# Two transformer blocks: mixed attention, token mixers, gated FFN, 256 tokens

A Trainium2 kernel in Tile, and a series of changes to it. Each change is traced through the code, then its result is given.

The kernel runs its weight products as a list of units. `run_units` fetches weights into `raw` slots by DMA, splits them into `hi` and `lo` F32R tiles, and two units later calls the unit's `fn`, which accumulates three TensorE matmuls per k-slice in PSUM. The other work (transposes, attention, norms) is written as generators held in the lists `self.fast` and `self.slow`; `run_units` calls `self.pump()` after each unit, and `need` finishes a lane up to a named task. Product banks come from `mm` (`psM`, four slots), except those of the `w_branch` products, which like the smaller results come from `bank` (`psA`, three slots, and `psX`, one, which passes to `mm` after `to_five`). Per-token statistics lie in columns of `self.stat`, and `rpow` on GpSimd turns them into the scales in `self.rs`. Tile places every semaphore from the order in which the code writes the instructions.

## The inputs

The reference program's inputs, by name, type and shape:

~~~text
x: float32 [1, 256, 2048]
norm_w: float32 [1, 2048]
w_in: float32 [1, 2048, 17492]
fox_b_f: float32 [1, 4]
diff_lq1: float32 [1, 64]
diff_lk1: float32 [1, 64]
diff_lq2: float32 [1, 64]
diff_lk2: float32 [1, 64]
diff_subln_w: float32 [1, 128]
w_branch: float32 [1, 4, 512, 2048]
w_out: float32 [1, 2048, 2048]
rel_bias: float32 [32, 12]
final_norm_w: float32 [2048]
p_2: float32 [1, 1, 256, 256]
norm_mix_g_2: float32 [1, 2048]
w_in_2: float32 [1, 2048, 4096]
sgu_ln_g_2: float32 [1, 4, 128]
sgu_ln_b_2: float32 [1, 4, 128]
sgu_w_2: float32 [1, 4, 128, 128]
sgu_b_2: float32 [1, 4, 128]
sc_conv_w_2: float32 [1, 3, 512]
cf_conv_w_2: float32 [1, 31, 512]
cf_conv_b_2: float32 [1, 512]
cf_ln_g_2: float32 [1, 512]
cf_ln_b_2: float32 [1, 512]
pool_w_2: float32 [1, 4, 128, 128]
pool_scale_2: float32 [1, 512]
w_out_2: float32 [1, 2048, 2048]
norm_ffn_g_2: float32 [1, 2048]
w_gate_2: float32 [1, 2048, 5632]
w_up_2: float32 [1, 2048, 5632]
w_down_2: float32 [1, 5632, 2048]
norm_ple_g_2: float32 [1, 2048]
w_ple_gate_2: float32 [1, 2048, 2048]
w_ple_proj_2: float32 [1, 256, 2048]
final_norm_g_2: float32 [2048]
~~~

## The kernel

This version passes the check below. Parts that the changes do not touch are left out, as marked.

~~~python
import math
from contextlib import ExitStack
import numpy as np
import concourse.bass as bass
import concourse.tile as tile
from concourse import mybir
F32 = mybir.dt.float32
F32R = mybir.dt.float32r
AF = mybir.ActivationFunctionType
ALU = mybir.AluOpType
AX = mybir.AxisListType
PSUM = bass.MemoryType.PSUM
DRAM = bass.MemoryType.DRAM
P = 128
T = 256
D = 2048
KD = D // P
NB = 4
BW = 512
FF = 5632
CH = 512
NBUCKET = 32
EPS = 1e-6
NEG = -1.0e30
TAKEN = -3.0e38
TOPK = 64
START = ((1,), (1,), (1, 1), (2, 2), (2, 2), (2, 2))
NRAW = 3
NWIDE = 2
NHL = 3
POOL_WINDOWS = (2, 4, 8, 16)
LAMBDA_INIT = 0.8 - 0.6 * math.exp(-0.3 * 0)
C_Z, C_GATE, C_DSA, C_IQ, C_IK = 0, 2048, 10240, 11776, 12800
C_FOX, C_FF, C_DIFF, C_DIL = 12880, 14416, 14420, 15956
# ... lines 35 to 72 left out
COLS = (
# ... lines 74 to 76 left out
TILED = ("w_out", "w_in_2", "w_out_2", "w_gate_2", "w_up_2", "w_down_2", "w_ple_gate_2", "w_ple_proj_2")
NSMALL = 84
NCOL = sum(n for _, n in COLS)
# ... lines 80 to 101 left out
class Task:
    def __init__(self, gen, lane):
        self.gen, self.lane, self.done = gen, lane, False
    def step(self):
# ... lines 106 to 110 left out
    def finish(self):
        while not self.done:
            self.step()
FFN_PLAN = dict(
# ... lines 115 to 119 left out
GATE_PLAN = dict(
# ... lines 121 to 131 left out
class Unit:
    def __init__(self, src, nk, ncols, fn, load=None):
        self.nk, self.ncols, self.fn = nk, ncols, fn
        self.load = load or Load(src, nk, ncols)
# ... lines 136 to 141 left out
class Kernel:
    def __init__(self, tc, a):
# ... lines 144 to 146 left out
        self.units = []
    def add(self, gen, slow=False, name=None):
        lane = self.slow if slow else self.fast
        t = Task(gen, lane)
        lane.append(t)
        if name is not None:
            self.named[name] = t
        return t
# ... lines 155 to 164 left out
    def need(self, name):
        t = self.named[name]
        while not t.done:
            f = t.lane[0]
            f.finish()
            t.lane.remove(f)
    def gemm(self, w, kts, lhs, evac, fresh=None, need=None, sizes=(4,), add=True, bank=None):
        groups, i = [], 0
        while i < len(kts):
# ... lines 174 to 197 left out
        return units
    def product(self, ps, lhs, k, m, hi, lo, first, last):
        nc, (xh, xl), ts = self.nc, lhs, slice(m * P, m * P + P)
        nc.tensor.matmul(ps, xh[:, k, ts], lo, start=first, stop=False)
        nc.tensor.matmul(ps, xh[:, k, ts], hi, start=False, stop=False)
        nc.tensor.matmul(ps, xl[:, k, ts], hi, start=False, stop=last)
    def plan_loads(self):
        items = self.units
        for i, u in enumerate(items):
            for x in u.loads:
                x.need, x.unit = i, u
            u.load.last = i
            for pair in u.before + u.after:
                for x in pair:
# ... lines 212 to 215 left out
        for x in loads:
            x.slot = min(range(NRAW), key=lambda n: free[n])
            x.after = free[x.slot]
            for u, v in windows:
                if u < x.need and x.last < v:
                    n = min(range(NRAW, NRAW + NWIDE), key=lambda n: free[n])
                    if max(free[n], u) < x.after:
# ... lines 223 to 226 left out
    def run_units(self):
        nc, total = self.nc, len(self.units)
        loads, hl = self.plan_loads(), {}
        def fetch(j):
            while loads and loads[0].after <= j:
                x = loads.pop(0)
                pool = self.pw if x.slot < NRAW else self.pS
                t = pool.tile([P, 4 * CH], F32, tag=f"raw{x.slot}", name="raw", bufs=1)
                x.v = t[:, : x.nk * x.ncols].rearrange("p (k n) -> p k n", k=x.nk)
                k = 0
                for n in x.unit.parts if x.unit.load is x else [x.nk]:
                    if x.unit.load is x:
                        x.unit.beside(k, k + n)
                    nc.sync.dma_start(out=x.v[:, k : k + n, :], in_=x.src[:, k : k + n, :])
                    k += n
        def plus(pairs):
            for x, y in pairs:
                nc.vector.tensor_tensor(out=x.flat(), in0=x.flat(), in1=y.flat(), op=ALU.add)
        fetch(-1)
        for j in range(total + NHL - 1):
            q = j - (NHL - 1)
            late = j < total and self.units[j].late
            if late:
                self.units[q].fn(*hl.pop(q))
            if j < total:
                u = self.units[j]
                c = u.nk * u.ncols
                hi = self.pw.tile([P, 4 * CH], F32R, tag="hi", name="hi", bufs=NHL)
                lo = self.pw.tile([P, 4 * CH], F32R, tag="lo", name="lo", bufs=NHL)
                plus(u.before)
                vv = u.load.flat()
                k = 0
                for n in u.parts:
# ... lines 260 to 266 left out
            if q >= 0:
                if not late:
                    self.units[q].fn(*hl.pop(q))
                self.pump()
            fetch(j)
    def pair_units(self, wl, wr, lhs, forms, evac_l, evac_r, need=None):
# ... lines 273 to 275 left out
        b11, b12, b21, b22 = (Load(src(w, r), 4, CH) for r in range(2) for w in (wl, wr))
        def product(key, x, hi, lo, first):
            xh, xl = x
            for k in range(4):
# ... lines 280 to 283 left out
        def bank(key):
            st[key] = self.mm()
        def keep(key, src, scale):
            st[key] = self.pS.tile([P, CH], F32, tag="sn", name="sn", bufs=4)
# ... lines 288 to 295 left out
        def p5(hi, lo):
# ... lines 297 to 300 left out
            keep("s5", "c", 1.0)
        def p6(hi, lo):
            product("b", forms()["F6"], hi, lo, False)
            keep("s2", "b", -1.0)
# ... lines 305 to 319 left out
            def fn(hi, lo):
                for m, key in enumerate(keys):
                    product(key, block(r, m), hi, lo, False)
                if then is not None:
                    then()
# ... lines 325 to 374 left out
    def forms_of(self, lhs, out):
        nc = self.nc
        hi, lo = lhs
        f = self.pS.tile([P, 4, 2, 4, P], F32R, tag="forms", name="forms")
        for n, key in enumerate(("F5", "F6", "F3", "F7")):
            out[key] = (f[:, n, 0], f[:, n, 1])
        for k in (0, 2):
            x = []
            for r in range(2):
                t = self.pS.tile([P, CH], F32, tag="sn", name="fx", bufs=4).rearrange("p (k t) -> p k t", k=2)
# ... lines 385 to 387 left out
            s = [self.pS.tile([P, CH], F32, tag="sn", name="fs", bufs=4).rearrange("p (f k t) -> p f k t", f=2, k=2) for _ in range(2)]
# ... lines 389 to 400 left out
    def bank(self):
        self.nat += 1
        pool = self.psX if not self.five and self.nat % 4 == 0 else self.psA
        return pool.tile([P, CH], F32, tag="mm" if pool is self.psX else "at", name="at")
    def transpose(self, out, in_):
        self.nc.tensor.transpose(out, in_, self.ident[: in_.shape[0], : in_.shape[0]])
    def rpow(self, out, s, n):
        nc = self.nc
        k = s.shape[-1]
        nc.gpsimd.tensor_scalar(out=out, in0=s, scalar1=1.0 / n, scalar2=EPS, op0=ALU.mult, op1=ALU.add)
        nc.gpsimd.tensor_tensor(out=out, in0=out, in1=self.mhalf[:, :k], op=ALU.pow)
    def split_ps(self, dst, k0, bank, n, scale=None):
        nc = self.nc
        hi, lo = dst
# ... lines 415 to 426 left out
    def split_sb(self, dst, k0, src, n):
# ... lines 428 to 431 left out
        nc.vector.tensor_tensor(out=l, in0=src, in1=h.bitcast(F32), op=ALU.subtract)
    def turn(self, src, nblk, k0, dst, scale=None):
        for b0 in range(0, nblk, 2):
            bank = self.bank()
# ... lines 436 to 451 left out
    def build(self):
        tc, nc, a = self.tc, self.nc, self.a
        with ExitStack() as es:
            es.enter_context(tc.manual_schedule())
            pc = es.enter_context(tc.tile_pool(name="pc", bufs=1))
            self.pw = es.enter_context(tc.tile_pool(name="pw", bufs=3))
            self.pA = es.enter_context(tc.tile_pool(name="pA", bufs=1))
            self.pst = es.enter_context(tc.tile_pool(name="pst", bufs=1))
            self.psM = es.enter_context(tc.tile_pool(name="psM", bufs=4, space=PSUM))
            self.psX = es.enter_context(tc.tile_pool(name="psX", bufs=1, space=PSUM))
            self.psA = es.enter_context(tc.tile_pool(name="psA", bufs=3, space=PSUM))
            self.five = False
            self.nat = self.nmm = 0
            self.pd = es.enter_context(tc.tile_pool(name="pd", bufs=1, space=DRAM))
            self.left = ExitStack()
            self.py = self.left.enter_context(tc.tile_pool(name="py", bufs=1))
            self.left1 = ExitStack()
            self.p1 = self.left1.enter_context(tc.tile_pool(name="p1", bufs=1))
            self.right = ExitStack()
            self.mhalf = pc.tile([P, 8], F32, name="mhalf")
            nc.gpsimd.memset(self.mhalf, -0.5)
            self.stat = self.pst.tile([P, 64], F32, name="stat")
            self.rs = self.pst.tile([P, 32], F32, name="rs")
            nc.scalar.copy(out=self.stat[:, 0:8], in_=self.mhalf)
            self.cols = pc.tile([P, NCOL], F32, name="cols")
            nc.scalar.dma_start(out=self.cols, in_=a["l_cols"])
            self.ident = pc.tile([P, P], F32, name="ident")
            nc.gpsimd.dma_start(out=self.ident, in_=a["c_ident"])
            self.ones = pc.tile([P, 1], F32, name="ones")
            nc.gpsimd.memset(self.ones, 1.0)
            self.o512 = pc.tile([P, P], F32, name="o512")
            nc.gpsimd.memset(self.o512, 1.0 / 512.0)
            self.col, r = {}, 0
            for name, n in COLS:
                self.col[name] = r
                r += n
            self.y = self.py.tile([P, 2, D], F32, name="y")
            self.first_block_units()
            self.second_block_units()
            self.start()
            self.bias_setup()
            self.run_units()
            self.left.close()
            self.right.close()
    def mm(self):
        self.nmm += self.five
        pool = self.psX if self.five and self.nmm % 5 == 0 else self.psM
        return pool.tile([P, CH], F32, tag="mm", name="mm")
    def to_five(self):
        self.five, self.nmm = True, 0
    def start(self):
# ... lines 503 to 506 left out
        gain = self.wcol("norm_w")
        def load(k0, k1):
            nc.sync.dma_start(out=raw[:, k0:k1, :], in_=a["l_xT"][:, k0:k1, :])
        def split(k0, k1):
            for k in range(k0, k1):
                nc.scalar.activation(out=hi[:, k, :], in_=raw[:, k, :], func=AF.Copy, scale=gain(k))
                nc.vector.scalar_tensor_tensor(
                    out=lo[:, k, :], in0=raw[:, k, :], scalar=gain(k), in1=hi[:, k, :].bitcast(F32), op0=ALU.mult, op1=ALU.subtract
                )
        k = 0
        for parts, u in zip(START, self.units):
            u.parts = parts
            u.beside = lambda k0, k1, k=k: load(k + k0, k + k1)
            u.pre = lambda k0, k1, k=k: split(k + k0, k + k1)
            k += u.nk
        assert k == KD
        n = len(START)
        def stats():
            for _ in range(n - 4):
                yield
            part = p1.tile([P, 3, T], F32, name="part")
            for i, (k0, k1) in enumerate(((0, 6), (6, 12), (12, 16))):
                sq = p1.tile([P, 4, 384], F32, tag=("L", "C", "eT")[i], name="sq", bufs=1).rearrange("p s u -> p (s u)")[:, : (k1 - k0) * T]
                nc.scalar.activation(out=sq, in_=raw[:, k0:k1, :].rearrange("p k t -> p (k t)"), func=AF.Square)
                nc.vector.tensor_reduce(out=part[:, i, :], in_=sq.rearrange("p (k t) -> p t k", t=T), axis=AX.X, op=ALU.add)
                yield
            bank = self.bank()
            for m in range(2):
                for i in range(3):
                    nc.tensor.matmul(bank[:, m : m + 1], part[:, i, m * P : m * P + P], self.ones, start=i == 0, stop=i == 2)
            nc.vector.tensor_copy(out=self.stat[:, 8:10], in_=bank[:, 0:2])
            self.rpow(self.rs[:, 0:2], self.stat[:, 8:10], D)
        self.add(stats(), name="stats")
    def r0(self, m):
        return self.rs[:, m : m + 1]
    def bias_setup(self):
        nc, a, p1 = self.nc, self.a, self.p1
        oh = p1.tile([P, 384], F32, name="oh")
        nc.gpsimd.dma_start(out=oh, in_=a["c_oh"])
        tab = p1.tile([P, 12], F32, name="tab")
# ... lines 547 to 549 left out
        self.mneg = p1.tile([P, 384], F32, name="mneg")
        self.upper = p1.tile([P, 2, T], F32, name="upper")
        self.bf = p1.tile([P, 4], F32, name="bf")
        self.lamv = p1.tile([P, 4, 64], F32, name="lamv")
        self.subln = p1.tile([P, P], F32, name="subln")
        self.bias = p1.tile([P, 12, T], F32, name="bias")
        dr0 = self.pd.tile([12, 384], F32, name="toep0")
        dr = self.pd.tile([P, 12 * 384], F32, name="toep")
        def gen():
            for _ in range(len(START) + 1):
                yield
            bank = self.bank()
            nc.tensor.matmul(bank[:12, :384], tab, oh, start=True, stop=True)
            row = p1.tile([P, 384], F32, tag="rel", name="row", bufs=2)
            nc.vector.tensor_copy(out=row[:12, :], in_=bank[:12, :384])
            nc.gpsimd.dma_start(out=dr0, in_=row[:12, :])
            nc.gpsimd.dma_start(out=self.mneg, in_=a["c_mneg"])
            one = dr0[0:1, :]
            nc.gpsimd.dma_start(out=dr, in_=bass.AP(tensor=one.tensor, offset=one.offset, ap=[[0, P], [1, 12 * 384]]))
            base = dr[0:1, :]
            for g in range(3):
                src = bass.AP(tensor=base.tensor, offset=base.offset + g * 1536 + 127, ap=[[12 * 384 - 1, P], [384, 4], [1, T]])
                nc.gpsimd.dma_start(out=self.bias[:, g * 4 : g * 4 + 4, :], in_=src)
            nc.gpsimd.dma_start(out=self.upper, in_=a["c_upper"])
            nc.gpsimd.dma_start(out=self.bf, in_=a["fox_b_f"].to_broadcast([P, 4]))
            for i, n in enumerate(("diff_lq1", "diff_lk1", "diff_lq2", "diff_lk2")):
                nc.gpsimd.dma_start(out=self.lamv[:, i, :], in_=a[n].to_broadcast([P, 64]))
            nc.gpsimd.dma_start(out=self.subln, in_=a["diff_subln_w"].to_broadcast([P, P]))
        self.add(gen(), slow=True)
    def softmax4(self, q, k, scale, bias0, bias1, op):
        nc, p1 = self.nc, self.p1
        L = p1.tile([P, 4, 384], F32, tag="L", name="L", bufs=1)
        nm = p1.tile([P, 8], F32, tag="nm", name="nm", bufs=2)
        sm = p1.tile([P, 8], F32, tag="sm", name="sm", bufs=2)
# ... lines 584 to 605 left out
    def weigh(self, slots, v, vh, out):
        nc, p1 = self.nc, self.p1
        L, n = self.L, len(slots)
        eT = p1.tile([P, 4, 384], F32, tag="eT", name="eT", bufs=1).rearrange("p a b -> p (a b)").rearrange("p (j s t) -> p j s t", j=3, s=4)
# ... lines 610 to 620 left out
        for m in range(2):
            bank = self.bank()
            for i, h in enumerate(vh):
                o = bank[:, i * P : i * P + P]
                if m == 0:
                    nc.tensor.matmul(o, eT[:, 0, i, :], v[:, 0, h * P : h * P + P], start=True, stop=True)
                else:
                    nc.tensor.matmul(o, eT[:, 1, i, :], v[:, 0, h * P : h * P + P], start=True, stop=False)
                    nc.tensor.matmul(o, eT[:, 2, i, :], v[:, 1, h * P : h * P + P], start=False, stop=True)
# ... lines 630 to 639 left out
    def first_block_units(self):
        nc, a = self.nc, self.a
        def w(c):
            skip = 0 if c < C_FOX else C_FOX - C_IK if c < C_FF else C_FOX - C_IK + C_DIFF - C_FF
            return a["t_w_in"][(c - skip) // CH]
        kx = [(k, k) for k in range(KD)]
        xl = lambda: self.xT
        p1 = self.p1
        st = self.st1 = {}
        st["kz"] = p1.tile([P, 2, T], F32, name="kz")
        nc.gpsimd.memset(st["kz"], 0.0)
        def tok_evac(then):
            def evac(ps):
                self.need("stats")
                t = p1.tile([P, 2, CH], F32, tag="tok", name="tok", bufs=2)
                for m in range(2):
                    nc.scalar.activation(out=t[:, m, :], in_=ps[m], func=AF.Copy, scale=self.r0(m))
                then(t)
            return evac
        def v_evac(key):
            def evac(ps):
                t = p1.tile([P, 2, CH], F32, tag="v", name="v", bufs=2)
                for m in range(2):
                    nc.scalar.activation(out=t[:, m, :], in_=ps[m], func=AF.Copy, scale=self.r0(m))
                st[key] = t
                self.add(self.attend[key](), slow=True, name=key)
            return evac
        st["iqT"] = {}
        def iq_then(half):
            def then(t):
                def gen():
                    yield
                    st["iqT"][half] = p1.tile([P, 4, T], F32, tag="k", name="iqT", bufs=3)
                    self.turn_plain(t, st["iqT"][half])
                self.add(gen())
            return then
        self.gemm(w(C_IQ), kx, xl, tok_evac(iq_then(0)), sizes=[sum(p) for p in START])
        self.gemm(w(C_IQ + CH), kx, xl, tok_evac(iq_then(1)))
        self.small_unit()
        def q_then(key):
            def then(t):
                def gen():
                    yield
                    st[key + "q"] = p1.tile([P, 4, T], F32, tag="q", name="qT", bufs=2)
                    self.turn_plain(t, st[key + "q"])
                self.add(gen())
            return then
        def k_then(key):
            def then(t):
                def gen():
                    yield
                    k = [p1.tile([P, 4, T], F32, tag="k", name="kT", bufs=3) for _ in range(2 if key == "diff" else 1)]
                    st[key + "k"] = k
                    if key == "diff":
                        nc.gpsimd.memset(k[0][64:128], 0.0)
                        nc.gpsimd.memset(k[1][0:64], 0.0)
                        for b0 in (0, 2):
                            bank = self.bank()
                            for i in range(2):
                                for m in range(2):
                                    self.transpose(bank[:, i * T + m * P : i * T + m * P + P], t[:, m, (b0 + i) * P : (b0 + i + 1) * P])
                            v = bank.rearrange("p (i t) -> p i t", i=2)
                            nc.scalar.copy(out=k[0][0:64, b0 : b0 + 2, :], in_=v[0:64])
                            nc.vector.tensor_copy(out=k[1][64:128, b0 : b0 + 2, :], in_=v[64:128])
                    else:
                        self.turn_plain(t, k[0])
                self.add(gen())
            return then
        self.attend = {"dsa": self.dsa, "fox": self.fox, "diff": self.diff, "dil": self.dil}
# ... lines 709 to 712 left out
        def z_evac(b):
            def evac(ps):
                self.need(("dsa", "fox", "diff", "dil")[b])
                t = p1.tile([P, 2, CH], F32, tag="tok", name="sil", bufs=2)
                for m in range(2):
                    nc.scalar.activation(out=t[:, m, :], in_=ps[m], func=AF.Silu, scale=self.r0(m))
                    ys = self.y[:, m, b * BW : (b + 1) * BW]
                    nc.vector.tensor_tensor(out=ys, in0=ys, in1=t[:, m, :], op=ALU.mult)
# ... lines 721 to 726 left out
        def g_evac(b, c):
            def evac(ps):
                if (b, c) == (0, 0):
                    self.to_merge()
                for m in range(2):
                    s = sig[b, c, m] = self.p2.tile([P, CH], F32, tag="sig", name="sig", bufs=4)
                    nc.scalar.activation(out=s, in_=ps[m], func=AF.Sigmoid, scale=self.r0(m))
                if (b, c) == (0, 0):
                    for i in range(2):
                        self.add(self.y_turn(i), name=("y", i))
            return evac
        def b_evac(b, c):
            def evac(ps):
                for m in range(2):
                    r = self.R[:, m, c * CH : (c + 1) * CH]
                    if b == 0:
                        nc.vector.tensor_tensor(out=r, in0=ps[m], in1=sig[b, c, m], op=ALU.mult)
                    else:
                        t = self.p2.tile([P, CH], F32, tag="tm", name="tm", bufs=2)
                        nc.vector.tensor_tensor(out=t, in0=ps[m], in1=sig[b, c, m], op=ALU.mult)
                        nc.vector.tensor_tensor(out=r, in0=r, in1=t, op=ALU.add)
                if c == 3 and b < 2:
                    self.add(self.y_turn(b + 2), name=("y", b + 2))
                if b == 3 and c > 1:
                    self.turn_sum(c)
# ... lines 752 to 759 left out
        def right_evac(b, c):
            def part(m, ps, plus):
                nc.vector.tensor_tensor(out=plus, in0=ps, in1=plus, op=ALU.add)
                s = sig[b, c, m] = self.p2.tile([P, CH], F32, tag="sig", name="sig", bufs=4)
# ... lines 764 to 784 left out
        def o_evac(c):
            def evac(ps):
                cs = slice(c * CH, c * CH + CH)
                for m in range(2):
                    r = self.R[:, m, cs]
                    nc.vector.tensor_tensor(out=r, in0=ps[m], in1=self.xr[:, m, cs], op=ALU.add)
                    self.square(self.p3, r, 16 + m * 4 + c)
                    nc.vector.tensor_tensor(out=r, in0=r, in1=self.fw[:, cs], op=ALU.mult)
                    self.square(self.p3, r, 24 + m * 4 + c)
                if c == 0:
                    self.uT = self.new_A()
                self.add(self.turn_gen(lambda m: self.R[:, m, cs], 4 * c, lambda: self.uT, self.wcol("norm_mix_g_2")), name=("u", c))
                if c == 3:
                    self.total(32, 16, 4)
                    rs, sc = self.rs, self.stat[:, 36:38]
                    self.rpow(rs[:, 2:4], self.stat[:, 32:34], D)
                    nc.gpsimd.tensor_tensor(out=sc, in0=rs[:, 2:4], in1=rs[:, 2:4], op=ALU.mult)
                    nc.gpsimd.tensor_tensor(out=sc, in0=sc, in1=self.stat[:, 34:36], op=ALU.mult)
                    self.rpow(rs[:, 4:6], sc, D)
                    nc.gpsimd.tensor_tensor(out=rs[:, 4:6], in0=rs[:, 4:6], in1=rs[:, 2:4], op=ALU.mult)
            return evac
        wo = a["t_w_out"]
        for c in range(4):
            self.gemm(wo[c], kx, lambda: self.mT, o_evac(c), fresh=self.to_out if c == 0 else None, need=lambda gi: ("m", gi))
    def wcol(self, name):
        o = self.col[name]
        return lambda k: self.cols[:, o + k : o + k + 1]
    def turn_gen(self, src, k0, dst, scale=None):
        yield
        self.turn(src, 4, k0, dst(), scale)
    def y_turn(self, b):
        yield
        t = self.p2.tile([P, 2, 4, T], F32R, tag="yT", name="yT", bufs=2)
        self.yT[b] = (t[:, 0], t[:, 1])
        self.turn(lambda m: self.y[:, m, b * BW : (b + 1) * BW], 4, 0, self.yT[b])
    def new_A(self):
        t = self.pA.tile([P, 2, KD, T], F32R, tag="A", name="xA")
        return t[:, 0], t[:, 1]
    def new_B(self):
        t = self.pB.tile([P, 2, KD, T], F32R, tag="B", name="xB")
        return t[:, 0], t[:, 1]
    def square(self, pool, src, j):
        t = pool.tile([P, CH], F32, tag="junk", name="junk", bufs=2)
        self.nc.scalar.activation(out=t, in_=src, func=AF.Square, accum_out=self.stat[:, j : j + 1])
    def total(self, out, src, n):
        self.nc.vector.tensor_reduce(
            out=self.stat[:, out : out + n], in_=self.stat[:, src : src + 4 * n].rearrange("p (m c) -> p m c", c=4), axis=AX.X, op=ALU.add
        )
    def to_merge(self):
        self.drain(self.fast)
# ... lines 835 to 837 left out
        self.p2 = self.left.enter_context(tc.tile_pool(name="p2", bufs=1))
        pR = self.right.enter_context(tc.tile_pool(name="pR", bufs=1, side="right"))
        self.R = pR.tile([P, 2, D], F32, name="R")
        self.wide = ExitStack()
        self.pS = self.wide.enter_context(tc.tile_pool(name="pS", bufs=1, side="right"))
        self.add(self.forms_of(self.xT, self.gforms), slow=True, name="gforms")
    def to_sums(self):
        self.wide.close()
        self.pB = self.right.enter_context(self.tc.tile_pool(name="pB", bufs=1, side="right"))
# ... lines 847 to 849 left out
    def turn_sum(self, c):
        def gen():
            self.turn(lambda m: self.R[:, m, c * CH : (c + 1) * CH], 4, 4 * c, self.mT)
            yield from ()
        self.add(gen(), name=("m", c))
    def to_out(self):
        self.left.close()
        nc, a = self.nc, self.a
        self.left = ExitStack()
        self.p3 = self.left.enter_context(self.tc.tile_pool(name="p3", bufs=1))
        self.xr = self.p3.tile([P, 2, D], F32, name="xr")
        self.fw = self.p3.tile([P, D], F32, name="fw")
        nc.gpsimd.dma_start(out=self.xr, in_=a["x"][0].rearrange("(m p) d -> p m d", p=P))
        nc.gpsimd.dma_start(out=self.fw, in_=a["final_norm_w"][None, :].to_broadcast([P, D]))
    def small_unit(self):
        nc, p1, st = self.nc, self.p1, self.st1
        def fn(hi, lo):
# ... lines 867 to 872 left out
            smr = p1.tile([P, 384], F32, tag="rel", name="smr", bufs=2)[:, :T]
            nc.scalar.copy(out=smr[:84, :], in_=ps[:84, :T])
            def gen():
                yield
                sm = st["sm"] = p1.tile([P, 2, 84], F32, name="smt")
                bank = self.bank()
                for m in range(2):
                    self.transpose(bank[:, m * 84 : m * 84 + 84], smr[:84, m * P : m * P + P])
                for m in range(2):
                    nc.scalar.activation(out=sm[:, m, :], in_=bank[:, m * 84 : m * 84 + 84], func=AF.Copy, scale=self.r0(m))
                kk = p1.tile([P, 384], F32, tag="rel", name="kk", bufs=2)[:, :T].rearrange("p (m a b) -> p m a b", m=2, a=2)
                nc.vector.tensor_copy(out=kk, in_=sm[:, :, None, 0:64].to_broadcast([P, 2, 2, 64]))
                iw = st["iw"] = p1.tile([P, 2, 16], F32, name="iw")
                nc.vector.tensor_scalar(out=iw, in0=sm[:, :, 64:80], scalar1=16 ** -0.5 * 64 ** -0.5, scalar2=None, op0=ALU.mult)
                kz = st["kz"]
                yield
                yield
                bank = self.bank()
                for m in range(2):
                    self.transpose(bank[:, m * P : m * P + P], kk[:, m].rearrange("p a b -> p (a b)"))
                nc.scalar.copy(out=kz[0:64, 0, :], in_=bank[0:64, :T])
                nc.vector.tensor_copy(out=kz[64:128, 1, :], in_=bank[64:128, :T])
# ... lines 895 to 897 left out
    def scores(self):
# ... lines 899 to 901 left out
        acc = p1.tile([P, 384], F32, name="acc")
        yield
        for b in range(8):
            for half in range(2):
# ... lines 906 to 909 left out
                r = p1.tile([P, 384], F32, tag="rel", name="rel", bufs=2)
# ... lines 911 to 916 left out
        m8 = p1.tile([P, 16], F32, name="m8")
# ... lines 918 to 929 left out
    def dsa(self):
        nc, p1, st = self.nc, self.p1, self.st1
        bs = p1.tile([P, 4, 384], F32, tag="C", name="bs", bufs=1)
# ... lines 933 to 942 left out
    def fox(self):
        nc, p1, st = self.nc, self.p1, self.st1
        fl = p1.tile([P, 2, 4], F32, name="fl")
        f2 = p1.tile([P, 2, 4], F32, name="f2")
        lg = p1.tile([P, 2, 4], F32, name="lg")
        nc.vector.tensor_tensor(out=fl, in0=st["sm"][:, :, 80:84], in1=self.bf[:, None, :].to_broadcast([P, 2, 4]), op=ALU.add)
        u = p1.tile([P, 2, 4], F32, name="fu")
        d = p1.tile([P, 2, 4], F32, name="fd")
# ... lines 951 to 965 left out
        cq = p1.tile([P, 8], F32, name="cq")
# ... lines 967 to 969 left out
        cum = p1.tile([P, T], F32, name="cum")
        nc.scalar.copy(out=cum[:4, :], in_=bank[:4, T : 2 * T])
        yield
        C = p1.tile([P, 4, 384], F32, tag="C", name="Cf", bufs=1)
# ... lines 974 to 990 left out
    def diff(self):
# ... lines 992 to 994 left out
        pr = p1.tile([P, 2, 64], F32, name="lampr")
# ... lines 996 to 1023 left out
        ss = p1.tile([P, 8], F32, name="dss")
        rr = p1.tile([P, 8], F32, name="drr")
        for m in range(2):
            o = self.y[:, m, 2 * BW : 3 * BW]
            j = p1.tile([P, 2, CH], F32, tag="tok", name="junk", bufs=2)[:, 0, :]
# ... lines 1029 to 1043 left out
    def to_mixers(self):
# ... lines 1045 to 1047 left out
        p4 = self.p4 = self.left.enter_context(self.tc.tile_pool(name="p4", bufs=1))
        self.oT = self.new_B()
        ld = nc.gpsimd.dma_start
        wr = self.wm = p4.tile([P, 4, P], F32, name="wm")
        ld(out=wr, in_=a["l_sguT"])
        self.lng = p4.tile([P, CH], F32, name="lng")
        self.lnb = p4.tile([P, CH], F32, name="lnb")
        self.sgb = p4.tile([P, CH], F32, name="sgb")
        for t, n in ((self.lng, "sgu_ln_g_2"), (self.lnb, "sgu_ln_b_2"), (self.sgb, "sgu_b_2")):
            ld(out=t, in_=a[n].rearrange("a h d -> a (h d)").to_broadcast([P, CH]))
        self.band = p4.tile([P, 3, 4, P], F32, name="band")
        ld(out=self.band, in_=a["c_band"])
        self.plw = p4.tile([P, 4, P], F32, name="plw")
        ld(out=self.plw, in_=a["pool_w_2"][0].rearrange("g c d -> c g d"))
        nc.gpsimd.affine_select(out=wr, in_=wr, pattern=[[0, 4], [1, P]], compare_op=ALU.is_ge, fill=0.0, base=0, channel_multiplier=-1)
    def second_block_units(self):
# ... lines 1064 to 1069 left out
        def tok():
            return self.p4.tile([P, 2, CH], F32, tag="tok", name="tok", bufs=4)
        def tr(w=T):
            return self.p4.tile([P, 4, 288], F32, tag="tr", name="tr", bufs=4)[:, :, :w]
        def act(key, func):
            def evac(ps):
                t = mx[key] = tok()
                for m in range(2):
                    nc.scalar.activation(out=t[:, m, :], in_=ps[m], func=func, scale=rr(m))
            return evac
        def gated(key, out, pad, then):
            def evac(ps):
                t = mx.pop(key)
                for m in range(2):
                    nc.vector.scalar_tensor_tensor(out=t[:, m, :], in0=ps[m], scalar=rr(m), in1=t[:, m, :], op0=ALU.mult, op1=ALU.mult)
                def gen():
                    yield
                    x = mx[out] = tr(T + pad)
                    nc.gpsimd.memset(x[:, :, 0:pad], 0.0)
                    self.turn_plain(t, x[:, :, pad:])
                self.add(gen())
                then()
# ... lines 1092 to 1180 left out
        def u_evac(ps):
            act("u", AF.Gelu_apprx_tanh)(ps)
            u = mx["u"]
            def gen():
                yield
                sp = mx["sp"]
                for b0 in (0, 2):
                    bank = self.bank()
                    for i in range(2):
                        for m in range(2):
                            self.transpose(bank[:, i * T + m * P : i * T + m * P + P], u[:, m, (b0 + i) * P : (b0 + i + 1) * P])
                    o = sp[:, b0 : b0 + 2, :]
                    nc.vector.tensor_tensor(out=o, in0=bank.rearrange("p (i t) -> p i t", i=2), in1=o, op=ALU.mult)
                self.split_sb(self.oT, 0, sp, 4)
# ... lines 1195 to 1203 left out
        def bg_evac(ps):
            act("bg", AF.Copy)(ps)
            t = mx["bg"]
            def gen():
                yield
                acc = mx["sc"]
                for b0 in (0, 2):
                    bank = self.bank()
                    for i in range(2):
                        for m in range(2):
                            self.transpose(bank[:, i * T + m * P : i * T + m * P + P], t[:, m, (b0 + i) * P : (b0 + i + 1) * P])
                    o = acc[:, b0 : b0 + 2, :]
                    nc.vector.tensor_tensor(out=o, in0=bank.rearrange("p (i t) -> p i t", i=2), in1=o, op=ALU.mult)
                self.split_sb(self.oT, 4, acc, 4)
# ... lines 1218 to 1221 left out
        def d_evac(ps):
            act("d", AF.Copy)(ps)
            z = mx["d"]
            def gen():
                yield
                pt = tr()
                for g0 in (0, 2):
                    bank = self.bank()
                    for i in range(2):
                        g = g0 + i
                        gs = slice(g * P, g * P + P)
                        o = bank[:, i * T : i * T + T]
                        nc.tensor.matmul(o[:, 0:P], z[:, 0, gs], self.band[:, 0, g, :], start=True, stop=True)
                        nc.tensor.matmul(o[:, P:T], z[:, 0, gs], self.band[:, 1, g, :], start=True, stop=False)
                        nc.tensor.matmul(o[:, P:T], z[:, 1, gs], self.band[:, 2, g, :], start=False, stop=True)
                    v = bank.rearrange("p (i t) -> p i t", i=2)
                    (nc.scalar.copy if g0 else nc.vector.tensor_copy)(out=pt[:, g0 : g0 + 2, :], in_=v)
                yield
                for g0 in (0, 2):
                    bank = self.bank()
                    for i in range(2):
                        nc.tensor.matmul(bank[:, i * T : i * T + T], self.plw[:, g0 + i, :], pt[:, g0 + i, :], start=True, stop=True)
                    ps_ = self.col["pool_scale_2"]
                    self.split_ps(self.oT, 12 + g0, bank, 2, lambda k: self.cols[:, ps_ + k - 12 : ps_ + k - 11])
            self.add(gen(), name="od")
        self.gemm(w[7], kx, ul, d_evac)
        def mo_evac(c):
            def evac(ps):
                cs = slice(c * CH, c * CH + CH)
                if c == 0:
                    self.yT2 = self.new_A()
                for m in range(2):
                    r = self.R[:, m, cs]
                    nc.vector.scalar_tensor_tensor(out=r, in0=r, scalar=self.rs[:, 2 + m : 3 + m], in1=ps[m], op0=ALU.mult, op1=ALU.add)
                    t = tok()[:, 0, :]
                    nc.scalar.activation(out=t, in_=r, func=AF.Square, accum_out=self.stat[:, m * 4 + c : m * 4 + c + 1])
                self.add(self.turn_gen(lambda m: self.R[:, m, cs], 4 * c, lambda: self.yT2, self.wcol("norm_ffn_g_2")), name=("h2", c))
                if c == 3:
                    self.total(58, 0, 2)
                    self.rpow(self.rs[:, 6:8], self.stat[:, 58:60], D)
# ... lines 1262 to 1268 left out
    def to_ffn(self):
        self.left.close()
        self.left = ExitStack()
        self.p5 = self.left.enter_context(self.tc.tile_pool(name="p5", bufs=1))
        self.wide = ExitStack()
        self.pS = self.wide.enter_context(self.tc.tile_pool(name="pS", bufs=1))
    def to_tail(self):
        self.wide.close()
        nc, a = self.nc, self.a
        p6 = self.p6 = self.left.enter_context(self.tc.tile_pool(name="p6", bufs=1))
        pt = p6.tile([P, 2, T], F32, name="ptok")
        nc.gpsimd.dma_start(out=pt, in_=a["l_pT"])
        self.fg = p6.tile([P, D], F32, name="fg")
        nc.gpsimd.dma_start(out=self.fg, in_=a["final_norm_g_2"][None, :].to_broadcast([P, D]))
        t = p6.tile([P, 2, 2, T], F32R, name="pT")
        self.pT = (t[:, 0], t[:, 1])
        def gen():
            for _ in range(4):
                yield
            self.split_sb(self.pT, 0, pt, 2)
        self.add(gen(), slow=True, name="pT")
    def ffn_units(self):
# ... lines 1291 to 1295 left out
        def gate_evac(ps):
            for m in range(2):
                s = sg[m] = self.p5.tile([P, CH], F32, tag="sg", name="sg", bufs=2)
                nc.scalar.activation(out=s, in_=ps[m], func=AF.Silu, scale=r3(m))
        def up_evac(g, i):
            def part(m, ps, plus=None):
                s = sg[m]
                if plus is not None:
# ... lines 1304 to 1311 left out
            return part
        def both(part):
            return lambda ps: [part(m, ps[m]) for m in range(2)]
        def down_evac(g, c):
            def evac(ps):
                cs = slice(c * CH, c * CH + CH)
                for m in range(2):
                    r = self.R[:, m, cs]
                    nc.vector.tensor_tensor(out=r, in0=r, in1=ps[m], op=ALU.add)
                if g < 2:
                    return
                for m in range(2):
                    self.square(self.p6, self.R[:, m, cs], m * 4 + c)
                if c == 0:
                    self.y3T = self.new_A()
                self.add(self.turn_gen(lambda m: self.R[:, m, cs], 4 * c, lambda: self.y3T, self.wcol("norm_ple_g_2")), name=("h3", c))
                if c == 3:
                    self.total(58, 0, 2)
                    self.rpow(self.rs[:, 10:12], self.stat[:, 58:60], D)
            return evac
        c0 = 0
        for g, n in enumerate((4, 4, 3)):
            lhs, pairs = lambda: self.yT2, []
            for i in range(n):
                if g == 0 and i == 0:
                    def fresh():
                        self.to_ffn()
                        self.add(self.forms_of(self.yT2, forms), name="forms")
                    ffn0 = self.gemm(wg[0], kx, lhs, gate_evac, fresh=fresh, need=lambda gi: ("h2", gi))[0]
                    self.gemm(wu[0], kx, lhs, both(up_evac(0, 0)))
                else:
                    need = "forms" if g == 0 and i == 1 else None
                    pairs.append(self.pair_units(wg[c0 + i], wu[c0 + i], lhs, lambda: forms, gate_evac, up_evac(g, i), need))
            self.weave(pairs, FFN_PLAN)
            kts = [(c0 * 4 + k, k) for k in range(4 * n)]
            for c in range(4):
                tail = g == 2 and c == 0
                us = self.gemm(wd[c], kts, lambda: self.actT, down_evac(g, c), fresh=self.to_tail if tail else None, need=lambda gi, g=g: ("act", g, gi))
                if tail:
                    self.windows.append((ffn0, us[0]))
            c0 += n
        wpg, wpp = a["t_w_ple_gate_2"], a["t_w_ple_proj_2"]
        r4 = lambda m: self.rs[:, 10 + m : 11 + m]
        def pg_evac(ps):
            for m in range(2):
                s = sg[m] = self.p5.tile([P, CH], F32, tag="sg", name="sg", bufs=2)
                nc.scalar.activation(out=s, in_=ps[m], func=AF.Sigmoid, scale=r4(m))
        def pp_evac(c):
            def evac(ps):
                cs = slice(c * CH, c * CH + CH)
                for m in range(2):
                    r, s = self.R[:, m, cs], sg[m]
                    nc.vector.tensor_tensor(out=s, in0=ps[m], in1=s, op=ALU.mult)
                    nc.vector.tensor_tensor(out=r, in0=r, in1=s, op=ALU.add)
                    self.square(self.p6, r, 8 + m * 4 + c)
                def gen():
                    yield
                    for m in range(2):
                        r = self.R[:, m, cs]
                        nc.vector.tensor_tensor(out=r, in0=r, in1=self.fg[:, cs], op=ALU.mult)
                self.add(gen())
            return evac
        for c in range(3):
            self.gemm(wpg[c], kx, lambda: self.y3T, pg_evac, need=(lambda gi: ("h3", gi)) if c == 0 else None)
            self.gemm(wpp[c], [(0, 0), (1, 1)], lambda: self.pT, pp_evac(c), need=(lambda gi: "pT") if c == 0 else None)
        cs = slice(3 * CH, D)
        gate = self.gemm(wpg[3], kx, None, None, add=False)
        proj = self.gemm(wpp[3], [(0, 0), (1, 1)], None, None, add=False)
        units, kept, ps = gate + proj, {}, {}
        def tile_of(m, i):
            hi, lo = kept[i]
            if i == 0:
                ps["g", m] = self.mm()
            if i < 4:
                for k in range(4):
                    self.product(ps["g", m], self.y3T, 4 * i + k, m, hi[:, k, :], lo[:, k, :], i + k == 0, i == 3 and k == 3)
            if i == 3:
                ps["s"] = self.p5.tile([P, CH], F32, tag="sg", name="sg", bufs=2)
                nc.scalar.activation(out=ps["s"], in_=ps["g", m], func=AF.Sigmoid, scale=r4(m))
            if i == 4:
                pp = self.mm()
                for k in range(2):
                    self.product(pp, self.pT, k, m, hi[:, k, :], lo[:, k, :], k == 0, k == 1)
                r, s = self.R[:, m, cs], ps["s"]
                nc.vector.tensor_tensor(out=s, in0=pp, in1=s, op=ALU.mult)
                nc.vector.tensor_tensor(out=r, in0=r, in1=s, op=ALU.add)
                self.square(self.p6, r, 11 + m * 4)
                self.finish(m)
        for i, u in enumerate(units):
            def fn(hi, lo, i=i):
                kept[i] = hi, lo
                tile_of(0, i)
                if i < 2:
                    tile_of(1, i)
                if i == 4:
                    for j in range(2, 5):
                        tile_of(1, j)
            u.fn = fn
        self.units += units
    def finish(self, m):
        nc, rs = self.nc, self.rs
        self.total(60 + m, 8 + m * 4, 1)
        self.rpow(rs[:, 12 + m : 13 + m], self.stat[:, 60 + m : 61 + m], D)
        out = self.a["out"][0]
        s = rs[:, 12 + m : 13 + m]
        for c in range(4):
            cs = slice(c * CH, c * CH + CH)
            r = self.R[:, m, cs]
            if c % 2 == 0:
                nc.scalar.activation(out=r, in_=r, func=AF.Copy, scale=s)
            elif c == 1:
                nc.vector.tensor_scalar(out=r, in0=r, scalar1=s, scalar2=None, op0=ALU.mult)
            else:
                nc.vector.scalar_tensor_tensor(out=r, in0=r, scalar=s, in1=self.fg[:, cs], op0=ALU.mult, op1=ALU.mult)
            nc.sync.dma_start(out=out[m * P : m * P + P, cs], in_=r)
_INS = (
    "x fox_b_f diff_lq1 diff_lk1 diff_lq2 diff_lk2 diff_subln_w rel_bias final_norm_w sgu_ln_g_2 sgu_ln_b_2 sgu_b_2 pool_w_2 "
    "final_norm_g_2 "
).split()
def kernel(**inputs):
    import concourse.bacc as bacc
    from concourse.bass_utils import run_bass_kernel_spmd
    nc = bacc.Bacc("TRN2", target_bir_lowering=False, num_devices=1)
    arrays, aps = {}, {}
# ... lines 1436 to 1438 left out
    for name, value in data.items():
        v = np.ascontiguousarray(value)
        arrays[f"in_{name}_dram"] = v
        aps[name] = nc.dram_tensor(f"in_{name}_dram", v.shape, mybir.dt.from_np(v.dtype), kind="ExternalInput").ap()
    aps["out"] = nc.dram_tensor("out_0_dram", (1, T, D), F32, kind="ExternalOutput").ap()
# ... lines 1444 to 1448 left out
~~~

## The check

Each version is built for the chip and then run in the instruction-level simulator with its race detector on. The run must end, and the outputs must be finite and agree with the reference within bounds. A version can fail by a data race (a PSUM bank conflict among them), a semaphore race, a deadlock, NaN or inf, wrong values, a read of memory that it has not written, or a refusal by the build. The simulator fills memory that was never written with NaN and refuses most reads of bytes that still belong to an earlier tile. Tile gives a tile its slot at its first write; tiles of one tag take their slots in the order in which the code first writes them, while other ready work may be reordered; a deadlock over slots is found when the kernel is built.

## Change 1, to the kernel above

~~~diff
--- before.py
+++ after.py
@@ -486,6 +486,11 @@
                 self.col[name] = r
                 r += n
             self.y = self.py.tile([P, 2, D], F32, name="y")
+            w = self.p1.tile([P, 4, 384], F32, tag="C", name="idle", bufs=1).rearrange("p s u -> p (s u)")[:, :T]
+            nc.vector.memset(w, 0.0)
+            bank = self.bank()
+            for _ in range(6):
+                nc.tensor.matmul(bank[:, :T], w[:, :P], w, start=True, stop=True)
             self.first_block_units()
             self.second_block_units()
             self.start()
~~~

The change writes zeros to a tile `idle` of tag `C` and runs six matmuls on it into a bank from `self.bank()` whose result nothing reads. Two things are to be checked: whether `idle` releases the slot of tag `C` before `sq` is first written there, and whether every later `self.bank()` tile gets a slot with `self.nat` shifted by one.

`idle` takes tag `C` of `self.p1` with `bufs=1`. It is touched by `nc.vector.memset(w, 0.0)` over 256 columns and by six matmuls that read only those columns; none waits for a load or a task. `stats` writes its second `sq` to tag `C` after `self.start()`, so `idle` is first in the tag's order. The slot is released after the sixth matmul and `sq` can take it.

The new `self.bank()` makes `self.nat` 1, and 1 % 4 is not 0, so it takes one of three `psA` slots, with no reader to hold it past the sixth matmul. Later calls shift one place between `psA` and `psX`; both give `[P, CH]` F32, one 2 KiB bank. Before `to_five`, `mm` leaves `psX` alone; after it, `bank` uses `psA` whatever `self.nat` is. Until `to_five`, any four calls in a row still take three `psA` tiles and one `psX` tile, so a request still waits for no holder later than the fourth call before it, and the shift brings no request nearer to its holder. `stats`, `bias_setup`, `k_then`, `u_evac` and `bg_evac` also read each bank out before the next call, with no `yield` between, so in them the holder's readers stand ahead of the new request.

Verdict: it passes the check.

Result: the version passed the check.

## Change 2, on top of change 1

~~~diff
--- before.py
+++ after.py
@@ -235,9 +235,12 @@
                 x.v = t[:, : x.nk * x.ncols].rearrange("p (k n) -> p k n", k=x.nk)
                 k = 0
                 for n in x.unit.parts if x.unit.load is x else [x.nk]:
-                    if x.unit.load is x:
+                    first = x.unit is self.units[0]
+                    if x.unit.load is x and not first:
                         x.unit.beside(k, k + n)
                     nc.sync.dma_start(out=x.v[:, k : k + n, :], in_=x.src[:, k : k + n, :])
+                    if first:
+                        x.unit.beside(k, k + n)
                     k += n
         def plus(pairs):
             for x, y in pairs:
@@ -653,6 +656,11 @@
         st = self.st1 = {}
         st["kz"] = p1.tile([P, 2, T], F32, name="kz")
         nc.gpsimd.memset(st["kz"], 0.0)
+        def after_stats(evac):
+            def gen(ps):
+                evac(ps)
+                yield from ()
+            return lambda ps: self.add(gen(ps))
         def tok_evac(then):
             def evac(ps):
                 self.need("stats")
@@ -678,7 +686,7 @@
                     self.turn_plain(t, st["iqT"][half])
                 self.add(gen())
             return then
-        self.gemm(w(C_IQ), kx, xl, tok_evac(iq_then(0)), sizes=[sum(p) for p in START])
+        self.gemm(w(C_IQ), kx, xl, after_stats(tok_evac(iq_then(0))), sizes=[sum(p) for p in START])
         self.gemm(w(C_IQ + CH), kx, xl, tok_evac(iq_then(1)))
         self.small_unit()
         def q_then(key):
@@ -828,9 +836,9 @@
     def new_B(self):
         t = self.pB.tile([P, 2, KD, T], F32R, tag="B", name="xB")
         return t[:, 0], t[:, 1]
-    def square(self, pool, src, j):
+    def square(self, pool, src, j, scale=1.0):
         t = pool.tile([P, CH], F32, tag="junk", name="junk", bufs=2)
-        self.nc.scalar.activation(out=t, in_=src, func=AF.Square, accum_out=self.stat[:, j : j + 1])
+        self.nc.scalar.activation(out=t, in_=src, func=AF.Square, scale=scale, accum_out=self.stat[:, j : j + 1])
     def total(self, out, src, n):
         self.nc.vector.tensor_reduce(
             out=self.stat[:, out : out + n], in_=self.stat[:, src : src + 4 * n].rearrange("p (m c) -> p m c", c=4), axis=AX.X, op=ALU.add
@@ -1368,12 +1376,16 @@
                     r, s = self.R[:, m, cs], sg[m]
                     nc.vector.tensor_tensor(out=s, in0=ps[m], in1=s, op=ALU.mult)
                     nc.vector.tensor_tensor(out=r, in0=r, in1=s, op=ALU.add)
-                    self.square(self.p6, r, 8 + m * 4 + c)
+                    self.square(self.p6, r, 8 + m * 4 + c, D ** -0.5)
                 def gen():
                     yield
                     for m in range(2):
                         r = self.R[:, m, cs]
                         nc.vector.tensor_tensor(out=r, in0=r, in1=self.fg[:, cs], op=ALU.mult)
+                    if c == 2:
+                        part = self.stat[:, 8:16].rearrange("p (m c) -> p m c", c=4)[:, :, 0:3]
+                        nc.vector.tensor_reduce(out=self.stat[:, 60:62], in_=part, axis=AX.X, op=ALU.add)
+                        nc.vector.tensor_scalar(out=self.stat[:, 60:62], in0=self.stat[:, 60:62], scalar1=EPS, scalar2=None, op0=ALU.add)
                 self.add(gen())
             return evac
         for c in range(3):
@@ -1400,7 +1412,7 @@
                 r, s = self.R[:, m, cs], ps["s"]
                 nc.vector.tensor_tensor(out=s, in0=pp, in1=s, op=ALU.mult)
                 nc.vector.tensor_tensor(out=r, in0=r, in1=s, op=ALU.add)
-                self.square(self.p6, r, 11 + m * 4)
+                self.square(self.p6, r, 11 + m * 4, D ** -0.5)
                 self.finish(m)
         for i, u in enumerate(units):
             def fn(hi, lo, i=i):
@@ -1415,8 +1427,9 @@
         self.units += units
     def finish(self, m):
         nc, rs = self.nc, self.rs
-        self.total(60 + m, 8 + m * 4, 1)
-        self.rpow(rs[:, 12 + m : 13 + m], self.stat[:, 60 + m : 61 + m], D)
+        s = rs[:, 12 + m : 13 + m]
+        nc.gpsimd.tensor_tensor(out=s, in0=self.stat[:, 11 + m * 4 : 12 + m * 4], in1=self.stat[:, 60 + m : 61 + m], op=ALU.add)
+        nc.gpsimd.tensor_tensor(out=s, in0=s, in1=self.mhalf[:, :1], op=ALU.pow)
         out = self.a["out"][0]
         s = rs[:, 12 + m : 13 + m]
         for c in range(4):
@@ -1428,7 +1441,7 @@
                 nc.vector.tensor_scalar(out=r, in0=r, scalar1=s, scalar2=None, op0=ALU.mult)
             else:
                 nc.vector.scalar_tensor_tensor(out=r, in0=r, scalar=s, in1=self.fg[:, cs], op0=ALU.mult, op1=ALU.mult)
-            nc.sync.dma_start(out=out[m * P : m * P + P, cs], in_=r)
+            (nc.scalar if m == 1 and c == 2 else nc.sync).dma_start(out=out[m * P : m * P + P, cs], in_=r)
 _INS = (
     "x fox_b_f diff_lq1 diff_lk1 diff_lq2 diff_lk2 diff_subln_w rel_bias final_norm_w sgu_ln_g_2 sgu_ln_b_2 sgu_b_2 pool_w_2 "
     "final_norm_g_2 "
~~~

The change loads the first unit's weights before `x`, defers the first product's evacuation to a task, scales the final squares, precomputes part of `finish` and moves one output DMA. Two things are to be checked: whether the deferred evacuation frees its `psM` banks before a later product needs them, and whether `self.stat[:, 60:62]` holds the scaled three-column sums plus `EPS` before `finish` reads it.

`START` gives the first product units 0 to 5; the second has units 6 to 9. Each accumulates in `ps[0]` and `ps[1]`, and `psM` has four slots. `run_units` calls `self.pump()` after each `fn`, and `range(n - 4)` counts those calls as steps. `stats` takes two empty steps, three partial sums and one with `rpow`, the last at unit 5. The deferred task stands behind it in `self.fast`, runs at unit 6, and calls `self.need("stats")` itself. Its reads free two banks while the second product holds the other two, before unit 10.

`pp_evac` puts sums of `r` squared over `D` into columns 8 to 10 and 12 to 14. The `c == 2` task reduces `[:, :, 0:3]` into `self.stat[:, 60:62]` and adds `EPS`. It needs two steps, and five calls of `self.pump()` precede the unit with `finish(0)`. `finish` adds column `11 + m * 4`, scaled alike, and raises to -0.5, which equals `rpow` over `D`. The moved loads keep their data order under Tile, and the output blocks stay disjoint.

Verdict: it passes the check.

Result: the version passed the check.

## Change 3, on top of change 2

~~~diff
--- before.py
+++ after.py
@@ -538,6 +538,7 @@
                 nc.scalar.activation(out=sq, in_=raw[:, k0:k1, :].rearrange("p k t -> p (k t)"), func=AF.Square)
                 nc.vector.tensor_reduce(out=part[:, i, :], in_=sq.rearrange("p (k t) -> p t k", t=T), axis=AX.X, op=ALU.add)
                 yield
+            yield
             bank = self.bank()
             for m in range(2):
                 for i in range(3):
~~~

The change adds one `yield` to `stats`, so that its matmuls, the write of `self.stat[:, 8:10]` and the call of `rpow` come one step later. Two things are to be checked: whether every read of `self.rs[:, 0:2]` through `r0` follows its write by `rpow`, and whether the first product's deferred evacuation frees its `psM` banks before a later product needs them.

`tok_evac` calls `self.need("stats")` before its activations with `self.r0(m)`, and `need` finishes `t.lane[0]` until `stats` is done. The deferred evacuation of units 0 to 5 passes that call. So does the second product's evacuation, which is not deferred and comes with unit 9. `small_unit`, `v_evac`, `z_evac`, `g_evac` and `right_evac` belong to later units. Every read of `self.rs[:, 0:2]` is thus written after `rpow`, and Tile turns that order into waits.

`stats` now has two empty yields, three after partial sums and the new one: seven steps. At one step per `self.pump()`, as `range(n - 4)` counts them, they fall at units 0 to 6, and the deferred task behind it in `self.fast` runs at unit 7. A faster lane only brings it forward, since `stats` stands ahead of it in `self.fast` and is done before it starts. The first product holds two of the four `psM` slots and the second, units 6 to 9, the other two. The activations that free the first pair are written before unit 10, and what they wait for, the matmuls of units 0 to 5 and the instructions of `stats`, is written ahead of them.

Verdict: it passes the check.

Result: the version passed the check.

## Change 4, to the kernel above

~~~diff
--- before.py
+++ after.py
@@ -648,6 +648,11 @@
         st = self.st1 = {}
         st["kz"] = p1.tile([P, 2, T], F32, name="kz")
         nc.gpsimd.memset(st["kz"], 0.0)
+        def after_stats(evac):
+            def gen(ps):
+                evac(ps)
+                yield from ()
+            return lambda ps: self.add(gen(ps))
         def tok_evac(then):
             def evac(ps):
                 self.need("stats")
@@ -673,7 +678,7 @@
                     self.turn_plain(t, st["iqT"][half])
                 self.add(gen())
             return then
-        self.gemm(w(C_IQ), kx, xl, tok_evac(iq_then(0)), sizes=[sum(p) for p in START])
+        self.gemm(w(C_IQ), kx, xl, after_stats(tok_evac(iq_then(0))), sizes=[sum(p) for p in START])
         self.gemm(w(C_IQ + CH), kx, xl, tok_evac(iq_then(1)))
         self.small_unit()
         def q_then(key):
@@ -823,9 +828,9 @@
     def new_B(self):
         t = self.pB.tile([P, 2, KD, T], F32R, tag="B", name="xB")
         return t[:, 0], t[:, 1]
-    def square(self, pool, src, j):
+    def square(self, pool, src, j, scale=1.0):
         t = pool.tile([P, CH], F32, tag="junk", name="junk", bufs=2)
-        self.nc.scalar.activation(out=t, in_=src, func=AF.Square, accum_out=self.stat[:, j : j + 1])
+        self.nc.scalar.activation(out=t, in_=src, func=AF.Square, scale=scale, accum_out=self.stat[:, j : j + 1])
     def total(self, out, src, n):
         self.nc.vector.tensor_reduce(
             out=self.stat[:, out : out + n], in_=self.stat[:, src : src + 4 * n].rearrange("p (m c) -> p m c", c=4), axis=AX.X, op=ALU.add
@@ -1369,6 +1374,10 @@
                     for m in range(2):
                         r = self.R[:, m, cs]
                         nc.vector.tensor_tensor(out=r, in0=r, in1=self.fg[:, cs], op=ALU.mult)
+                    if c == 2:
+                        part = self.stat[:, 8:16].rearrange("p (m c) -> p m c", c=4)[:, :, 0:3]
+                        nc.vector.tensor_reduce(out=self.stat[:, 60:62], in_=part, axis=AX.X, op=ALU.add)
+                        nc.vector.tensor_scalar(out=self.stat[:, 60:62], in0=self.stat[:, 60:62], scalar1=EPS, scalar2=None, op0=ALU.add)
                 self.add(gen())
             return evac
         for c in range(3):
@@ -1395,7 +1404,7 @@
                 r, s = self.R[:, m, cs], ps["s"]
                 nc.vector.tensor_tensor(out=s, in0=pp, in1=s, op=ALU.mult)
                 nc.vector.tensor_tensor(out=r, in0=r, in1=s, op=ALU.add)
-                self.square(self.p6, r, 11 + m * 4)
+                self.square(self.p6, r, 11 + m * 4, D ** -0.5)
                 self.finish(m)
         for i, u in enumerate(units):
             def fn(hi, lo, i=i):
~~~

The change defers the first product's evacuation to a task, gives `square` a `scale` used at the call before `finish`, and writes partial sums to `self.stat[:, 60:62]`. Two things are to be checked: whether the deferred evacuation frees its `psM` banks before a later product needs them, and whether the four columns that `finish` totals carry the one scale that `rpow` expects.

`stats` is added to `self.fast` in `start`; the deferred evacuation is added behind it at unit 5 and calls `self.need("stats")` itself. It holds two of the four `psM` slots, and the second product, units 6 to 9, takes the other two. At one step per `self.pump()` the task runs at unit 6, so its banks are free before unit 10.

`pp_evac` still calls `self.square(self.p6, r, 8 + m * 4 + c)`, so `scale` is 1.0 and columns 8 to 10 and 12 to 14 hold plain sums of squares over 512 columns each. The call before `finish` passes `D ** -0.5`, so column `11 + m * 4` holds its sum divided by 2048. `finish` totals all four with `self.total(60 + m, 8 + m * 4, 1)`, overwriting the new partial sums, and `rpow` multiplies the total by `1 / D` again.

The last quarter of each row thus counts 1/2048 of its weight. For quarters of equal energy the mean square is 0.75 of the true one, so `s`, which multiplies every output, is about 1.155 times its right value.

Verdict: it gives wrong values.

Result: the version gave wrong values.

~~~text
output 0 (1, 256, 2048): relative error 1.554e-01 (under 2e-2 is asked for); farthest at (0, 250, 576): -5.69218111038208 for -4.795055866241455
~~~

## Change 5, on top of change 2

~~~diff
--- before.py
+++ after.py
@@ -538,6 +538,7 @@
                 nc.scalar.activation(out=sq, in_=raw[:, k0:k1, :].rearrange("p k t -> p (k t)"), func=AF.Square)
                 nc.vector.tensor_reduce(out=part[:, i, :], in_=sq.rearrange("p (k t) -> p t k", t=T), axis=AX.X, op=ALU.add)
                 yield
+            yield
             bank = self.bank()
             for m in range(2):
                 for i in range(3):
@@ -1376,7 +1377,7 @@
                     r, s = self.R[:, m, cs], sg[m]
                     nc.vector.tensor_tensor(out=s, in0=ps[m], in1=s, op=ALU.mult)
                     nc.vector.tensor_tensor(out=r, in0=r, in1=s, op=ALU.add)
-                    self.square(self.p6, r, 8 + m * 4 + c, D ** -0.5)
+                    self.square(self.p6, r, 8 + m * 4 + c)
                 def gen():
                     yield
                     for m in range(2):
~~~

The change adds one `yield` to `stats` before its matmuls and calls `square` in `pp_evac` with its default scale. Two things are to be checked: whether the columns of `self.stat[:, 8:16]` that `finish` combines carry the scale its `pow` expects, and whether the first product's deferred evacuation follows `rpow` in `stats` and frees its `psM` banks before a later product needs them.

`pp_evac` now calls `self.square(self.p6, r, 8 + m * 4 + c)` with `scale=1.0`, so columns 8 to 10 and 12 to 14 hold plain sums of squares over 512 columns each. The `c == 2` task adds three of them per `m` into `self.stat[:, 60:62]` and adds `EPS`. Column `11 + m * 4` is still squared with `D ** -0.5` and holds its sum over 2048. `finish` adds the two and applies `op=ALU.pow` with `self.mhalf`; nothing there divides by `D`.

For a row whose quarters each have mean square q, the sum is about 1536 q where q is meant. `s` is therefore about 1/39 of its right value, and `finish` multiplies every output column by `s`, so the outputs nearly vanish.

At the second place, `stats` now has seven steps, at units 0 to 6, and the deferred task behind it in `self.fast` calls `self.need("stats")` before reading `self.r0(m)`. It runs at unit 7, while two products hold the four `psM` slots, and frees two before unit 10. That place holds; the scale decides.

Verdict: it gives wrong values.

Result: the version gave wrong values.

~~~text
output 0 (1, 256, 2048): relative error 9.745e-01 (under 2e-2 is asked for); farthest at (0, 250, 576): -0.1257806122303009 for -4.795055866241455
~~~
